# A change to a kernel

A Trainium2 kernel in Tile for eight cores. Each change is traced through the code before it is run; then its result is given, and at the end why.

## The inputs

From the reference program:

~~~python
D_MODEL = 2048
BATCH = 1
SEQ = 256
DEPTH = 2
PLE_DIM = 256
D_A = D_MODEL // 2
A_GROUPS = 8
CONV_A_WIDTH = 31
D_B = D_MODEL // 2
RG_HEADS = 8
RG_HEAD_DIM = D_B // RG_HEADS
CONV_B_WIDTH = 4
RG_C = 8.0
SB_HEADS = 16
SB_HEAD_DIM = D_MODEL // SB_HEADS
BLOCK_Q = 128
D_FF = 4 * D_MODEL
N_EVEN = (DEPTH + 1) // 2
N_ODD = DEPTH // 2
EPS = 1e-6
D_IN_REC = 2 * D_A + 2 * D_B
kernel_name = "hybrid_conformer_rglru_stickbreaking_trunk"
_drawn_inputs = setup_float32
def setup_float32(seed: int = 0) -> dict:
    key = jax.random.key(0)
    ks = jax.random.split(key, 32)
    f32 = jnp.float32
    nrm = lambda k, shape, fan_in: jax.random.normal(k, shape, f32) * (fan_in ** -0.5)
    gain = lambda k, shape: 1.0 + 0.05 * jax.random.normal(k, shape, f32)
    small = lambda k, shape: 0.02 * jax.random.normal(k, shape, f32)
    a_c = jax.random.uniform(ks[16], (N_EVEN, D_B), f32, 0.9, 0.999)
    a0 = a_c ** (1.0 / RG_C)
    rg_lambda = jnp.log(a0) - jnp.log1p(-a0)
    return {
        "x": jax.random.normal(ks[0], (BATCH, SEQ, D_MODEL), f32),
        "p": jax.random.normal(ks[1], (DEPTH, BATCH, SEQ, PLE_DIM), f32),
        "norm_mix_g": gain(ks[2], (DEPTH, D_MODEL)),
        "norm_mlp_g": gain(ks[3], (DEPTH, D_MODEL)),
        "norm_ple_g": gain(ks[4], (DEPTH, D_MODEL)),
        "norm_f_g": gain(ks[5], (D_MODEL,)),
        "w_in_rec": nrm(ks[6], (N_EVEN, D_MODEL, D_IN_REC), D_MODEL),
        "conv_a_w": nrm(ks[7], (N_EVEN, CONV_A_WIDTH, D_A), CONV_A_WIDTH),
        "conv_a_b": small(ks[8], (N_EVEN, D_A)),
        "ln_a_g": gain(ks[9], (N_EVEN, D_A)),
        "ln_a_b": small(ks[10], (N_EVEN, D_A)),
        "conv_b_w": nrm(ks[11], (N_EVEN, CONV_B_WIDTH, D_B), CONV_B_WIDTH),
        "conv_b_b": small(ks[12], (N_EVEN, D_B)),
        "w_rg_a": nrm(ks[13], (N_EVEN, RG_HEADS, RG_HEAD_DIM, RG_HEAD_DIM), RG_HEAD_DIM),
        "b_rg_a": small(ks[14], (N_EVEN, D_B)),
        "w_rg_x": nrm(ks[15], (N_EVEN, RG_HEADS, RG_HEAD_DIM, RG_HEAD_DIM), RG_HEAD_DIM),
        "b_rg_x": small(ks[17], (N_EVEN, D_B)),
        "rg_lambda": rg_lambda,
        "w_out_rec": nrm(ks[18], (N_EVEN, D_A + D_B, D_MODEL), D_A + D_B),
        "w_qkv": nrm(ks[19], (N_ODD, D_MODEL, 3 * D_MODEL), D_MODEL),
        "w_o_attn": nrm(ks[20], (N_ODD, D_MODEL, D_MODEL), D_MODEL),
        "w_mlp_up": nrm(ks[21], (DEPTH, D_MODEL, D_FF), D_MODEL),
        "w_mlp_down": nrm(ks[22], (DEPTH, D_FF, D_MODEL), D_FF),
        "w_ple_proj": nrm(ks[23], (DEPTH, PLE_DIM, D_MODEL), PLE_DIM),
        "w_ple_gate": nrm(ks[24], (DEPTH, D_MODEL, D_MODEL), D_MODEL),
    }
def setup_float32(seed=0):
    import zlib
    import numpy as np
    out = dict(_drawn_inputs(seed))
    spreads = {}
    factors = {'norm_ple_g': 7.326, 'conv_a_b': 3.157, 'ln_a_b': 6.832, 'b_rg_a': 52.824, 'b_rg_x': 29.04}
    for name, (base, spread) in spreads.items():
        noise = np.random.default_rng([zlib.crc32(name.encode()), seed]).standard_normal(out[name].shape)
        drawn = base * np.exp(spread * noise) if base else spread * noise
        out[name] = __import__('jax').numpy.asarray(drawn.astype(out[name].dtype))
    for name, factor in factors.items():
        out[name] = (out[name] * factor).astype(out[name].dtype)
    return out
def setup_inputs():
    return {k: jnp.asarray(v).astype(jnp.bfloat16) for k, v in setup_float32(0).items()}
~~~

## The kernel

This version passes the check below.

~~~python
from concourse import mybir
import concourse.bass as bass
from concourse import masks
ACT = mybir.ActivationFunctionType
ALU = mybir.AluOpType
AX = mybir.AxisListType
BF = mybir.dt.bfloat16
F32 = mybir.dt.float32
C8 = ("core_a", "core_b", "hbm")
G8 = [list(range(8))]
EPS = 1e-6
def input_shard_spec():
    return {
        "x": (None, None, "core_a"),
        "norm_mix_g": (None, "core_a"),
        "w_in_rec": (None, "core_a", ("core_b", "hbm")),
        "norm_mlp_g": (None, C8),
        "norm_ple_g": (None, C8),
        "norm_f_g": (C8,),
        "conv_a_w": (None, None, C8),
        "conv_a_b": (None, C8),
        "ln_a_g": (None, C8),
        "ln_a_b": (None, C8),
        "conv_b_w": (None, None, C8),
        "conv_b_b": (None, C8),
        "w_rg_a": (None, C8, None, None),
        "b_rg_a": (None, C8),
        "w_rg_x": (None, C8, None, None),
        "b_rg_x": (None, C8),
        "rg_lambda": (None, C8),
        "w_out_rec": (None, None, C8),
        "w_o_attn": (None, None, C8),
        "w_mlp_up": (None, None, C8),
        "w_ple_proj": (None, None, C8),
        "w_ple_gate": (None, None, C8),
    }
class K:
    def __init__(self, tc, ins, outs, pools, cc):
        self.tc, self.nc, self.ins, self.outs = tc, tc.nc, ins, outs
        self.p, self.pmm, self.ptp, self.psm, self.pacc = pools
        self.cc = cc
        self.wq = []
        self.gate = None
        self.stream = []
        self.semi = 0
    def t(self, shape, dt, name, tag=None):
        return self.p.tile(shape, dt, name=name, tag=tag or name)
    def ps(self, name, dt=F32, pool=None):
        pool = pool or self.pmm
        n = 512 if dt == F32 else 1024
        return pool.tile([128, n], dt, name=name, tag=pool.name)
    def mm(self, out, lhsT, rhs, first=True, last=True):
        return self.nc.tensor.matmul(out, lhsT=lhsT, rhs=rhs, start=first, stop=last)
    def after(self, d, prev):
        self.tc.add_manual_dep(
            d.ins, prev.ins.name,
            mybir.DependencyInfo(mybir.DependencyClass.Sync, mybir.DependencyReason.DATA),
            reason="weight stream order")
    def wload(self, out, in_, inflight=4):
        d = self.nc.sync.dma_start(out=out, in_=in_)
        if self.gate is not None:
            self.after(d, self.gate)
        if len(self.wq) >= inflight:
            self.after(d, self.wq[-inflight])
        self.wq.append(d)
        return d
    def add(self, name, tag, shape, src, store, pieces=4):
        st = {}
        kk = shape[1] // pieces
        for i in range(pieces):
            def go(i=i):
                if i == 0:
                    st["w"] = self.t(shape, BF, name, tag=tag) if tag is None or isinstance(tag, str) else tag
                    store.append(st["w"])
                a, b = i * kk, (i + 1) * kk
                self.wload(st["w"][:, a:b], src(a, b) if callable(src) else src[:, a:b])
            self.stream.append(go)
    def extra(self, fn):
        self.stream.append(fn)
    def pump(self, n):
        for _ in range(min(n, len(self.stream))):
            self.stream.pop(0)()
    def wload2(self, out, in_, n=4):
        kk = out.shape[1] // n
        for i in range(n):
            self.wload(out[:, i * kk:(i + 1) * kk], in_[:, i * kk:(i + 1) * kk])
    def sem(self):
        s = self.cc.sems[self.semi]
        self.semi += 1
        return s
    def gather(self, dst, src):
        s = self.sem()
        inc = self.cc.remote_dma_broadcast_einops(dst, src, remote_sem=s, repeat="R p f -> S p R f")
        self.cc.wait_inc(s, inc, acquire=[dst])
    def a2a(self, dst, src):
        s = self.sem()
        inc = self.cc.remote_dma_broadcast_einops(dst, src, remote_sem=s, rearrange="R p S f -> S p R f")
        self.cc.wait_inc(s, inc, acquire=[dst])
def kernel(tc, ins, outs):
    nc = tc.nc
    with (
        tc.sbuf_pool(name="sb", bufs=1) as p,
        tc.tile_pool(name="mm", bufs=4, space=bass.MemoryType.PSUM) as pmm,
        tc.tile_pool(name="tp", bufs=1, space=bass.MemoryType.PSUM) as ptp,
        tc.tile_pool(name="sm", bufs=1, space=bass.MemoryType.PSUM) as psm,
        tc.tile_pool(name="acc", bufs=2, space=bass.MemoryType.PSUM) as pacc,
    ):
        def mk(shape, dt, name):
            return p.tile(shape, dt, name=name, tag=name)
        XA = [mk([128, 8, 256], BF, f"xa{h}") for h in range(2)]
        XB = [mk([128, 8, 256], BF, f"xb{h}") for h in range(2)]
        RS = [mk([128, 8, 256], BF, f"rs{h}") for h in range(2)]
        BW = mk([128, 16, 256], BF, "bw")
        WQ = [mk([128, 16, 256], BF, f"wq{i}") for i in range(2)]
        P0 = mk([128, 8, 256], BF, "p0")
        XST = mk([128, 8, 2], F32, "xst")
        LNS = [mk([128, 8, 2], F32, f"lns{h}") for h in range(2)]
        ST = {(n, h): mk([128, 8, 1], F32, f"st{n}{h}") for n in ("h1", "h2", "h3", "h4", "h5", "h6") for h in range(2)}
        shared = [t[:] for t in XA + XB + RS + LNS + WQ + [BW, P0, XST]] + [t[:] for t in ST.values()]
        with tc.collective(replica_groups=G8, shared_outs=shared, sems=44) as cc:
            with tc.manual_schedule():
                body(K(tc, ins, outs, (p, pmm, ptp, psm, pacc), cc), XA, XB, RS, LNS, ST, BW, WQ, P0, XST)
def body(k, XA, XB, RS, LNS, ST, BW, WQ, P0, XST):
    nc, tc, ins = k.nc, k.tc, k.ins
    V, A, P, T = nc.vector, nc.scalar, nc.gpsimd, nc.tensor
    H2 = range(2)
    x = ins["x"]
    xn = k.t([128, 2, 1024], BF, "xn", tag="wqkv2")
    lam = k.t([128, 1], BF, "lam")
    prow0 = k.t([8, 128], BF, "prow0")
    prowA = k.t([35, 128], BF, "prowA")
    k.wload(xn[:, 0, :], x[0, 0:128, :])
    A.dma_start(out=lam[:], in_=ins["rg_lambda"].rearrange("o n -> n o"))
    A.dma_start(out=prow0[:], in_=ins["norm_mix_g"][0, :].rearrange("(r n) -> r n", n=128))
    A.dma_start(out=prowA[0:31, :], in_=ins["conv_a_w"][0])
    k.wload(xn[:, 1, :], x[0, 128:256, :])
    A.dma_start(out=prowA[31:35, :], in_=ins["conv_b_w"][0])
    identb = k.t([128, 128], BF, "identb")
    identf = k.t([128, 128], F32, "identf")
    onesb = k.t([128, 1], BF, "onesb")
    onesc = k.t([128, 1], F32, "onesc")
    onesm = k.t([128, 256], F32, "onesm")
    lneps = k.t([128, 2], F32, "lneps")
    mlow = k.t([128, 128], F32, "mlow")
    mupp = k.t([128, 128], F32, "mupp")
    masks.make_identity(nc, identb[:])
    wcount = [0]
    def warmup(n):
        wcount[0] += 1
        warm = k.ps(f"warm{wcount[0]}", F32, k.psm)
        for _ in range(n):
            k.mm(warm[:, 0:128], identb[:], identb[:])
    warmup(10)
    V.tensor_copy(identf[:], identb[:])
    V.memset(onesb[:], 1.0)
    V.memset(onesc[:], 1.0)
    V.memset(onesm[:], 1.0)
    V.memset(lneps[:, 0:1], 0.0)
    V.memset(lneps[:, 1:2], EPS / 8)
    neghalf = k.t([128, 1], F32, "neghalf")
    negone = k.t([128, 1], F32, "negone")
    V.memset(neghalf[:], -0.5)
    V.memset(negone[:], -1.0)
    yaP = k.t([128, 30 + 256], BF, "yaP")
    xrP = k.t([128, 4 + 256], BF, "xrP")
    V.memset(yaP[:, 0:30], 0.0)
    V.memset(xrP[:, 0:4], 0.0)
    winv = ins["w_in_rec"][0].rearrange("(k q) n -> q k n", q=128)
    win = [WQ[i][:].rearrange("p a b -> p (a b)").rearrange("p (k n) -> p k n", k=4) for i in H2]
    for kk in range(8):
        k.wload(win[kk // 4][:, kk % 4, :], winv[:, kk, :])
    pid = nc.sync.partition_id()
    own = (pid % 4) * 256
    prowB = k.t([6, 128], BF, "prowB")
    prowG = k.t([10, 128], BF, "prowG")
    xo = k.t([128, 2, 256], BF, "xo")
    pn = k.t([128, 2, 2, 256], BF, "pn", tag="jk")
    wpj = [k.t([128, 2, 256], BF, f"wpj{l}") for l in range(2)]
    wrg = k.t([128, 2, 128], BF, "wrg")
    gfb = k.t([128, 256], BF, "gfb")
    for i, nme in enumerate(["conv_a_b", "ln_a_g", "ln_a_b", "conv_b_b", "b_rg_a", "b_rg_x"]):
        P.dma_start(out=prowB[i:i + 1, :], in_=ins[nme][:, :])
    nc.sync.dma_start(out=prowG[8:10, :], in_=ins["norm_mix_g"][1, bass.ds(own, 256)].rearrange("(c n) -> c n", n=128))
    nc.sync.dma_start(out=wrg[:, 0, :], in_= ins["w_rg_a"][0, 0])
    nc.sync.dma_start(out=wrg[:, 1, :], in_= ins["w_rg_x"][0, 0])
    def wcol(src, name, store, tag=None):
        k.add(name, tag, [128, 16, 256], src.rearrange("(k q) n -> q k n", q=128), store)
    def wup(l, store):
        for j in range(4):
            k.add(f"up{l}_{j}", f"up{j}", [128, 16, 256], ins["w_mlp_up"][l].rearrange("(k q) n -> q k n", q=128)[:, :, j * 256:(j + 1) * 256], store)
    def wdown0(store):
        v = ins["w_mlp_down"][0].rearrange("(k q) n -> q k n", q=128)
        for j in range(4):
            k.add(f"dn0_{j}", f"dn{j}", [128, 8, 512], lambda a, b, j=j: v[:, bass.ds(pid * 8 + a, b - a), j * 512:(j + 1) * 512], store)
    def wdown1(store):
        v = ins["w_mlp_down"][1].rearrange("(R u q) n -> q R u n", R=8, q=128)
        for j in range(4):
            k.add(f"dn1_{j}", f"dn{j}", [128, 16, 256], lambda a, b, j=j: v[:, a % 8:a % 8 + b - a, 2 * j + a // 8, bass.ds(pid * 256, 256)], store)
    wout, up, dn, wg, wqkv, wo = [], ([], []), ([], []), [], [], []
    wcol(ins["w_out_rec"][0], "wout", wout, tag=BW)
    k.extra(lambda: nc.sync.dma_start(out=xo[:], in_=x[0, :, bass.ds(own, 256)].rearrange("(h t) n -> t h n", t=128)))
    wup(0, up[0])
    wdown0(dn[0])
    wcol(ins["w_ple_gate"][0], "wg0", wg)
    for l in range(2):
        k.extra(lambda l=l: k.wload(pn[:, l], ins["p"][l, 0].rearrange("(h t) n -> t h n", t=128)))
        k.extra(lambda l=l: k.wload(wpj[l][:], ins["w_ple_proj"][l].rearrange("(k q) n -> q k n", q=128)))
    qkvv = ins["w_qkv"][0].rearrange("(k q) (g n) -> q k g n", q=128, g=3)
    for g in range(3):
        k.add(f"wqkv{g}", WQ[g] if g < 2 else None, [128, 16, 256], qkvv[:, :, g, bass.ds(pid * 256, 256)], wqkv)
    wcol(ins["w_o_attn"][0], "wo", wo)
    wup(1, up[1])
    wdown1(dn[1])
    wcol(ins["w_ple_gate"][1], "wg1", wg, tag=BW)
    c8 = k.t([128, 2], F32, "c8")
    xs = k.t([128, 4], F32, "xs")
    xsp = k.t([128, 2], F32, "xsp")
    rx = k.t([128, 2], F32, "rx")
    junk = P0[:].rearrange("p r n -> p (r n)")
    junk2 = k.t([128, 512], BF, "junk2", tag="part1")
    A.activation(c8[:, 0:1], lam[:], ACT.Softplus, scale=-1.0)
    def xsq(h):
        A.activation(junk[:, 0:512], xn[:, h, 0:512], ACT.Square, scale=8192 ** -0.5, accum_out=xs[:, 2 * h:2 * h + 1])
    def xstat(h):
        V.scalar_tensor_tensor(junk2[:], xn[:, h, 512:1024], 1.0 / 8192, xn[:, h, 512:1024], op0=ALU.mult, op1=ALU.mult, accum_out=xs[:, 2 * h + 1:2 * h + 2])
    xsq(0)
    for h in H2:
        xstat(h)
    groups = [(V, 0, 4), (A, 4, 4)]
    pxt = [k.ps(f"pxt{b}", BF, k.pacc) for b in H2]
    def xtrans(h):
        for b, (_, k0, n) in enumerate(groups):
            for i in range(n):
                kk = k0 + i
                T.transpose(pxt[b][:, i * 256 + h * 128:i * 256 + h * 128 + 128], xn[:, h, kk * 128:(kk + 1) * 128], identb[:])
    g0 = k.t([128, 8], F32, "g0")
    parAb = k.t([128, 35], BF, "parAb")
    pt = k.ps("pt0", BF, k.ptp)
    xtrans(0)
    T.transpose(pt[:, 0:8], prow0[:], identb[0:8, 0:8])
    xtrans(1)
    pt2 = k.ps("pt2", BF, k.psm)
    T.transpose(pt2[:, 0:35], prowA[:], identb[0:35, 0:35])
    V.tensor_copy(g0[:], pt[:, 0:8])
    dga = k.t([128, 31, 128], BF, "dga", tag="wo")
    dgb = k.t([128, 4, 128], BF, "dgb")
    dgt = k.t([128, 2], BF, "dgt")
    def diags(dst, a, n):
        P.affine_select(out=dst, in_=parAb[:, a:a + n].unsqueeze(2).to_broadcast([128, n, 128]), compare_op=ALU.is_equal, fill=0.0, base=0, pattern=[[0, n], [-1, 128]], channel_multiplier=1)
    xT = k.t([128, 8, 256], BF, "xT", tag="wg0")
    for i in range(4):
        for b, (e, k0, n) in enumerate(groups):
            kk = k0 + i
            src = pxt[b][:, i * 256:(i + 1) * 256]
            if e is V:
                V.tensor_scalar(xT[:, kk, :], src, g0[:, kk:kk + 1], None, op0=ALU.mult)
            else:
                A.activation(xT[:, kk, :], src, ACT.Copy, scale=g0[:, kk:kk + 1])
    xsq(1)
    V.tensor_copy(parAb[:], pt2[:, 0:35])
    for h in H2:
        V.scalar_tensor_tensor(xsp[:, h:h + 1], xs[:, 2 * h:2 * h + 1], EPS / 8, xs[:, 2 * h + 1:2 * h + 2], op0=ALU.add, op1=ALU.add)
    k.gather(XST[:], xsp[:])
    diags(dgb[:], 31, 4)
    diags(dga[:, 0:16], 0, 16)
    V.tensor_reduce(xs[:, 0:2], XST[:].rearrange("p r s -> p s r"), op=ALU.add, axis=AX.X)
    P.tensor_tensor(rx[:], xs[:, 0:2], neghalf[:].to_broadcast([128, 2]), op=ALU.pow)
    diags(dga[:, 16:31], 16, 15)
    V.tensor_scalar(c8[:, 1:2], c8[:, 0:1], -4.0, None, op0=ALU.mult)
    V.tensor_scalar(c8[:, 0:1], c8[:, 0:1], 4.0, None, op0=ALU.mult)
    A.activation(dgt[:, 1:2], lam[:], ACT.Exp, scale=0.0)
    def bcast(val, name, n=1, pool=None):
        pb = k.ps("pb_" + name, F32, pool or k.psm)
        for i in range(n):
            k.mm(pb[:, i * 128:(i + 1) * 128], val[:, i:i + 1].to_broadcast([128, 128]), identf[:])
        return pb
    pu = [[k.ps(f"pu{h}{c}") for c in range(2)] for h in H2]
    upay = k.t([128, 2, 8, 128], BF, "upay", tag="dn3")
    UR = [RS[h][:].rearrange("p r n -> p (r n)")[:, 0:1024].rearrange("p (r n) -> p r n", r=8) for h in H2]
    def umm(h, kk):
        for c in range(2):
            k.mm(pu[h][c][:], xT[:, kk, h * 128:(h + 1) * 128], win[kk // 4][:, kk % 4, c * 512:(c + 1) * 512], kk == 0, kk == 7)
    def usend(h):
        A.activation(upay[:, h, 4:8, :].rearrange("p s n -> p (s n)"), pu[h][1][:], ACT.Copy, scale=rx[:, h:h + 1])
        k.gate = V.tensor_scalar(upay[:, h, 0:4, :].rearrange("p s n -> p (s n)"), pu[h][0][:], rx[:, h:h + 1], None, op0=ALU.mult)
        s = k.sem()
        inc = k.cc.remote_dma_broadcast_einops(UR[h], upay[:, h], remote_sem=s, rearrange="R p S f -> S p R f")
        k.cc.wait_inc(s, inc, acquire=[UR[h]])
    k.pump(2)
    for h, kk in ((0, 0), (1, 0), (0, 1), (1, 1), (0, 2), (1, 2), (0, 3), (1, 3), (0, 4), (0, 5), (1, 4), (0, 6), (0, 7)):
        umm(h, kk)
    usend(0)
    k.pump(3)
    parB = k.t([128, 6], F32, "parB")
    parG = k.t([128, 10], F32, "parG")
    parH = k.t([128, 6], F32, "parH")
    pt = k.ps("pt1", BF, k.ptp)
    T.transpose(pt[:, 0:6], prowB[:], identb[0:6, 0:6])
    V.tensor_copy(parB[:], pt[:, 0:6])
    V.tensor_scalar(parH[:], parB[:], 0.5, None, op0=ALU.mult)
    for kk in range(5, 7):
        umm(1, kk)
    def pc(i):
        return parB[:, i:i + 1] if i < 6 else parG[:, i - 6:i - 5]
    ya = [k.t([128, 128], F32, f"ya{h}") for h in H2]
    yq = [k.t([128, 128], BF, f"yq{h}") for h in H2]
    lnp = [k.t([128, 2], F32, f"lnp{h}") for h in H2]
    buf = {n: k.t([128, 256], F32, n, tag=t) for n, t in (("sg", "as0"), ("xcf", "ap0"), ("sA", "am1"), ("sB", "gk1"), ("th", "gk0"), ("gq", "gt1"), ("gr", "gt0"), ("hs", "ap1"), ("rg1", "as1"))}
    rg0 = k.t([128, 256], F32, "rg0", tag="part0")
    xcb = k.t([128, 256], BF, "xcb")
    hc = [slice(0, 128), slice(128, 256)]
    def B(n, h):
        return buf[n][:, hc[h]]
    pra, prr, pcb, pca, pgt = {}, {}, {}, {}, {}
    def recv(h):
        prr[h] = k.ps(f"prr{h}", F32, k.pacc)
        pra[h] = k.ps(f"pra{h}", F32, k.pacc)
        def turned(dst, g):
            for i in range(2):
                k.mm(dst, UR[h][:, g + 4 * i, :], identb[:], i == 0, i == 1)
        turned(prr[h][:, 0:128], 2)
        V.tensor_copy(xrP[:, 4 + h * 128:132 + h * 128], prr[h][:, hc[0]])
        turned(pra[h][:, 128:256], 1)
        turned(pra[h][:, 0:128], 0)
        turned(pra[h][:, 256:384], 3)
        A.activation(B("sg", h), pra[h][:, 128:256], ACT.Tanh, scale=0.5)
    def gated(h):
        V.scalar_tensor_tensor(yaP[:, 30 + h * 128:158 + h * 128], B("sg", h), 1.0, pra[h][:, 0:128], op0=ALU.add, op1=ALU.mult)
    def conv_b(h):
        pcb[h] = k.ps(f"pcb{h}")
        for i in range(4):
            k.mm(pcb[h][:, 0:128], dgb[:, i, :], xrP[:, h * 128 + i + 1:h * 128 + i + 129], i == 0, i == 3)
        V.tensor_scalar(xcb[:, hc[h]], pcb[h][:, 0:128], pc(3), None, op0=ALU.add)
        A.copy(B("gr", h), pra[h][:, 256:384])
        A.activation(B("xcf", h), pcb[h][:, 0:128], ACT.Identity, scale=0.5, bias=parH[:, 3:4])
    def conv_a(h, a, b):
        if a == 0:
            pca[h] = k.ps(f"pca{h}")
        for i in range(a, b):
            k.mm(pca[h][:, 0:128], dga[:, i, :], yaP[:, h * 128 + i:h * 128 + i + 128], i == 0, i == 30)
    def gates(h):
        ps = k.ps(f"pgt{h}")
        for j in range(2):
            k.mm(ps[:, hc[j]], wrg[:, j, :], xcb[:, hc[h]])
        A.activation(rg0[:, hc[h]], ps[:, hc[0]], ACT.Tanh, scale=0.5, bias=parH[:, 4:5])
        A.activation(B("sA", h), rg0[:, hc[h]], ACT.Exp, scale=c8[:, 1:2], bias=c8[:, 1:2])
        A.activation(B("th", h), rg0[:, hc[h]], ACT.Tanh, scale=c8[:, 0:1], bias=c8[:, 0:1])
        A.activation(B("rg1", h), ps[:, hc[1]], ACT.Tanh, scale=0.5, bias=parH[:, 5:6])
    def gelu_a(h):
        V.scalar_tensor_tensor(B("gq", h), B("gr", h), 0.044715, B("gr", h), op0=ALU.mult, op1=ALU.mult)
        V.scalar_tensor_tensor(B("gq", h), B("gq", h), 1.0, B("gr", h), op0=ALU.add, op1=ALU.mult)
    def gelu_t(h):
        A.activation(B("gq", h), B("gq", h), ACT.Tanh, scale=0.7978845608028654)
    def lru(h):
        V.tensor_tensor(B("sB", h), B("sA", h), B("sA", h), op=ALU.mult)
        V.scalar_tensor_tensor(B("th", h), B("sB", h), 1.0, B("th", h), op0=ALU.add, op1=ALU.mult)
        V.scalar_tensor_tensor(B("xcf", h), B("rg1", h), 1.0, B("xcf", h), op0=ALU.add, op1=ALU.mult)
    def root(h):
        A.activation(dgt[:, 1:2], lam[:], ACT.Sqrt, scale=0.0)
        A.activation(B("th", h), B("th", h), ACT.Sqrt)
        A.activation(dgt[:, 0:1], lam[:], ACT.Exp, scale=0.0)
    def scan(h):
        V.tensor_tensor(B("xcf", h), B("xcf", h), B("th", h), op=ALU.mult)
        V.tensor_tensor_scan(B("hs", h), B("sA", h), B("xcf", h), buf["hs"][:, 127:128] if h else 0.0, op0=ALU.mult, op1=ALU.add)
    ypay = [k.t([128, 2, 128], BF, f"ypay{h}", tag=f"pay{h}") for h in H2]
    def ymul(h):
        V.scalar_tensor_tensor(B("gr", h), B("gq", h), 1.0, B("gr", h), op0=ALU.add, op1=ALU.mult)
        V.scalar_tensor_tensor(ypay[h][:, 1, :], B("gr", h), 0.5, B("hs", h), op0=ALU.mult, op1=ALU.mult)
    def conv_ev(h):
        V.tensor_scalar(ya[h][:], pca[h][:, 0:128], 0.5, pc(0), op0=ALU.mult, op1=ALU.add)
        V.tensor_tensor(yq[h][:], ya[h][:], ya[h][:], op=ALU.mult)
    def ln_send(h):
        pl = k.ps(f"pls{h}")
        k.mm(pl[:, 0:1], ya[h][:], onesc[:])
        k.mm(pl[:, 1:2], yq[h][:], onesb[:])
        k.gate = V.scalar_tensor_tensor(lnp[h][:], pl[:, 0:2], 1.0 / 1024, lneps[:], op0=ALU.mult, op1=ALU.add)
        k.gather(LNS[h][:], lnp[h][:])
    s_ = [k.t([128, 2], F32, f"lnr{h}") for h in H2]
    q_ = [k.t([128, 1], F32, f"lnq{h}") for h in H2]
    m_ = [k.t([128, 1], F32, f"lnm{h}") for h in H2]
    z_ = [k.t([128, 128], F32, f"lnz{h}") for h in H2]
    pln = {}
    lnv = [k.t([128, 128], F32, f"lnv{h}", tag=f"hT{h}b") for h in H2]
    def ln_col(h, i, val, pool):
        pln[h, i] = k.ps(f"pln{h}{i}", F32, pool)
        k.mm(pln[h, i][:, 0:128], val.to_broadcast([128, 128]), identf[:])
    def ln_a(h):
        V.tensor_reduce(s_[h][:], LNS[h][:].rearrange("p r s -> p s r"), op=ALU.add, axis=AX.X)
        V.scalar_tensor_tensor(m_[h][:], s_[h][:, 0:1], s_[h][:, 0:1], s_[h][:, 1:2], op0=ALU.mult, op1=ALU.subtract)
        V.tensor_scalar(m_[h][:], m_[h][:], -1.0, EPS, op0=ALU.mult, op1=ALU.max)
        P.tensor_tensor(q_[h][:], m_[h][:], neghalf[:], op=ALU.pow)
        ln_col(h, 0, s_[h][:, 0:1], k.ptp)
    def ln_b(h):
        ln_col(h, 1, q_[h][:, 0:1], k.psm)
    def ln_z(h):
        z = z_[h]
        V.tensor_tensor(z[:], z[:], pln[h, 1][:, 0:128], op=ALU.mult)
        A.activation(B("sg", h), z[:], ACT.Tanh, bias=parH[:, 2:3], scale=parH[:, 1:2])
    def ln_c(h):
        V.tensor_tensor(z_[h][:], ya[h][:], pln[h, 0][:, 0:128], op=ALU.subtract)
    def ln_o(h):
        z, v = z_[h], lnv[h]
        V.tensor_scalar(v[:], z[:], parH[:, 1:2], parH[:, 2:3], op0=ALU.mult, op1=ALU.add)
        k.gate = V.scalar_tensor_tensor(ypay[h][:, 0, :], B("sg", h), 1.0, v[:], op0=ALU.add, op1=ALU.mult)
    def ysend(h):
        k.gather(XA[h][:], ypay[h][:].rearrange("p c t -> p (c t)"))
    umm(1, 7)
    usend(1)
    k.pump(6)
    recv(0)
    gated(0)
    P.dma_start(out=prowG[0:4, :], in_=ins["norm_mlp_g"].rearrange("l (c n) -> (l c) n", n=128))
    P.dma_start(out=prowG[4:8, :], in_=ins["norm_ple_g"].rearrange("l (c n) -> (l c) n", n=128))
    masks.make_lower_triangular(nc, mlow[:], 1.0, diag=False)
    conv_b(0)
    conv_a(0, 0, 10)
    gates(0)
    conv_a(0, 10, 24)
    gelu_a(0)
    gelu_t(0)
    recv(1)
    lru(0)
    conv_a(0, 24, 31)
    gated(1)
    conv_ev(0)
    root(0)
    conv_b(1)
    ln_send(0)
    k.pump(2)
    conv_a(1, 0, 8)
    gates(1)
    scan(0)
    ymul(0)
    conv_a(1, 8, 26)
    ln_a(0)
    ln_c(0)
    conv_a(1, 26, 31)
    ln_b(0)
    conv_ev(1)
    ln_z(0)
    ln_send(1)
    hT = [k.t([128, 2, 128], F32, f"hT0_{h}", tag=f"hT{h}a") for h in H2]
    pto = k.ps("pto", BF, k.pacc)
    for h in H2:
        for c in range(2):
            T.transpose(pto[:, h * 256 + c * 128:h * 256 + (c + 1) * 128], xo[:, h, c * 128:(c + 1) * 128], identb[:])
    pt = k.ps("pt3", BF, k.pacc)
    T.transpose(pt[:, 0:10], prowG[:], identb[0:10, 0:10])
    ln_o(0)
    ysend(0)
    k.pump(2)
    warmup(20)
    lru(1)
    root(1)
    ln_a(1)
    gelu_a(1)
    gelu_t(1)
    V.tensor_copy(hT[0][:].rearrange("p c t -> p (c t)"), pto[:, 0:256])
    V.tensor_copy(parG[:], pt[:, 0:10])
    ln_c(1)
    ln_b(1)
    scan(1)
    ymul(1)
    ln_z(1)
    ln_o(1)
    ysend(1)
    k.pump(2)
    V.tensor_copy(hT[1][:].rearrange("p c t -> p (c t)"), pto[:, 256:512])
    V.tensor_scalar(mupp[:], mlow[:], -1.0, 1.0, op0=ALU.mult, op1=ALU.add)
    pT = [k.t([128, 2, 256], BF, f"pT{l}") for l in range(2)]
    projT = k.t([128, 2, 256], F32, "projT")
    projK = k.t([128, 2, 256], F32, "projK")
    projG = k.t([128, 2, 256], F32, "projG")
    def p_trans(l):
        pt = k.ps(f"ptp{l}", BF, k.ptp)
        for c in range(2):
            for h in H2:
                T.transpose(pt[:, c * 256 + h * 128:c * 256 + h * 128 + 128], pn[:, l, h, c * 128:(c + 1) * 128], identb[:])
        V.tensor_copy(pT[l][:].rearrange("p c t -> p (c t)"), pt[:, 0:512])
    def p_proj(l):
        ps = k.ps(f"pj{l}")
        for j in range(2):
            for kk in range(2):
                if l == 0:
                    k.mm(ps[:, j * 256:(j + 1) * 256], wpj[0][:, kk, j * 128:(j + 1) * 128], pT[0][:, kk, :], kk == 0, kk == 1)
                else:
                    k.mm(ps[:, j * 256:(j + 1) * 256], pT[1][:, kk, j * 128:(j + 1) * 128], wpj[1][:, kk, :], kk == 0, kk == 1)
        A.copy((projT, projK)[l][:].rearrange("p c t -> p (c t)"), ps[:, 0:512])
    def p_gain():
        for h in H2:
            V.tensor_tensor(projG[:, h, :], projK[:, h, :], gfb[:], op=ALU.mult)
    GM = {"h1": 6, "h2": 10, "h3": 14, "h4": 8, "h5": 12}
    def scaled(h, nm):
        hg = k.t([128, 2, 128], F32, f"hg{nm}{h}", tag=f"hg{h}")
        for c in range(2):
            A.activation(hg[:, c, :], hT[h][:, c, :], ACT.Copy, scale=pc(GM[nm] + c))
        return hg
    def send_c(h, nm, c, delta, dst, hg, st):
        if c == 0:
            st["pay"] = k.t([128, 2, 128], BF, f"pay{nm}{h}", tag=f"pay{h}")
            st["new"] = k.t([128, 2, 128], F32, f"hT{nm}{h}", tag=f"hT{h}" + ("b" if nm in ("h1", "h3", "h5") else "a"))
            st["sq"] = k.t([128, 2, 128], BF, f"sq{nm}{h}", tag=f"sq{h}")
        pay, new, sq = st["pay"], st["new"], st["sq"]
        d = V.scalar_tensor_tensor(pay[:, c, :], delta, pc(GM[nm] + c), hg[:, c, :], op0=ALU.mult, op1=ALU.add)
        if c == 0:
            k.gate = d
        else:
            k.gather(dst[:], pay[:].rearrange("p c t -> p (c t)"))
        V.tensor_tensor(new[:, c, :], delta, hT[h][:, c, :], op=ALU.add)
        d = A.activation(sq[:, c, :], new[:, c, :], ACT.Square)
        if c == 1:
            hT[h] = new
            sqs[h] = sq, d
    def send(h, nm, delta, dst, hg):
        st = {}
        for c in range(2):
            send_c(h, nm, c, delta[c], dst, hg, st)
    sqs = [None, None]
    def stats(h, nm):
        sq, k.gate = sqs[h]
        pl = k.ps(f"pst{nm}{h}", F32, k.psm)
        for c in range(2):
            k.mm(pl[:, 0:1], sq[:, c, :], onesb[:], c == 0, c == 1)
        sp = k.t([128, 1], F32, f"sp{nm}{h}", tag=f"sp{h}")
        V.tensor_scalar(sp[:], pl[:, 0:1], 1.0 / 2048, EPS / 8, op0=ALU.mult, op1=ALU.add)
        k.gather(ST[nm, h][:], sp[:])
    hls = {}
    def tokpow(h, nm, e, name):
        m = k.t([128, 1], F32, f"ms{nm}{h}", tag=f"ms{h}")
        V.tensor_reduce(m[:], ST[nm, h][:].rearrange("p r s -> p (r s)"), op=ALU.add, axis=AX.X)
        r = k.t([128, 1], F32, f"{name}{nm}{h}", tag=f"{name}{h}")
        P.tensor_tensor(r[:], m[:], (neghalf if e == -0.5 else negone)[:], op=ALU.pow)
        hl = k.t([128, 2], BF, f"{name}hl{nm}{h}", tag=f"{name}hl{h}")
        P.tensor_copy(hl[:, 0:1], r[:])
        P.tensor_tensor(hl[:, 1:2], r[:], hl[:, 0:1], op=ALU.subtract)
        hls[h, nm] = hl
        return r
    def rstd_of(h, nm):
        return tokpow(h, nm, -0.5, "rstd")
    def bc_sb(val, h, nm):
        pb = k.ps("pb_" + nm + str(h), F32, k.psm)
        for i in range(2):
            k.mm(pb[:, 0:128], hls[h, nm][:, i:i + 1].to_broadcast([128, 128]), identb[:], i == 0, i == 1)
        b = k.t([128, 128], F32, f"bc{nm}{h}", tag=f"bc{h}")
        A.copy(b[:], pb[:, 0:128])
        return b
    def bc3(b, n):
        return b[:].unsqueeze(1).to_broadcast([128, n, 128])
    def colmm(h, w, X, name, mid=None):
        ps = [k.ps(f"{name}{c}") for c in range(2)]
        for c in range(2):
            for kk in range(16):
                k.mm(ps[c][:, 0:128], w[:, kk, c * 128:(c + 1) * 128], X(kk), kk == 0, kk == 15)
                if mid and c == 1 and kk == 7:
                    mid()
        return [q[:, 0:128] for q in ps]
    def xk(buf, h):
        return lambda kk: buf[h][:, kk // 2, (kk % 2) * 128:(kk % 2) * 128 + 128]
    def xy(buf, h):
        return lambda kk: buf[h][:, kk % 8, (kk // 8) * 128:(kk // 8) * 128 + 128]
    hid = {}
    def upu(l, h, u, mid=None):
        X = xk(XB, h)
        if (l, h) not in hid:
            hid[l, h] = k.t([128, 8, 128], BF, f"hid{l}{h}", tag=f"hid{h}")
        j, m = divmod(u, 2)
        ps = k.ps(f"pup{l}{h}{u}")
        for kk in range(16):
            k.mm(ps[:, 0:128], up[l][j][:, kk, m * 128:(m + 1) * 128], X(kk), kk == 0, kk == 15)
            if kk == 7 and mid:
                mid()
        r = k.t([128, 128], F32, f"rel{l}{h}{u}", tag=f"rel{u % 2}")
        A.activation(r[:], ps[:, 0:128], ACT.Relu)
        V.tensor_tensor(hid[l, h][:, u, :], r[:], r[:], op=ALU.mult)
    part = {}
    evac = {}
    prev = {}
    def dnu(l, h, u, mid=None):
        if (l, h) not in part:
            part[l, h] = P0[:].rearrange("p r n -> p (r n)").rearrange("p (m t) -> p m t", m=16) if h == 0 else k.t([128, 16, 128], BF, f"part{l}{h}", tag=f"part{h}")
        j, o = u // 2, (u % 2) * 2
        w = lambda m, kk: dn[l][j][:, kk, (o + m) * 128:(o + m + 1) * 128]
        if u == 0:
            pss = [k.ps(f"pdn{l}{h}{u}{m}") for m in range(2)]
            for m, kk in [(0, i) for i in range(7)] + [(1, i) for i in range(7)] + [(0, 7), (1, 7)]:
                k.mm(pss[m][:, 0:128], w(m, kk), hid[l, h][:, kk, :], kk == 0, kk == 7)
            for m in range(2):
                V.tensor_tensor(part[l, h][:, m, :], pss[m][:, 0:128], inv[h][:], op=ALU.mult)
            return
        ps = k.ps(f"pdn{l}{h}{u}")
        for m in range(2):
            for kk in range(8):
                k.mm(ps[:, m * 128:(m + 1) * 128], w(m, kk), hid[l, h][:, kk, :], kk == 0, kk == 7)
            if m == 0 and mid:
                mid()
        prev[l, h] = evac.get((l, h))
        evac[l, h] = V.tensor_tensor(part[l, h][:, 2 * u:2 * u + 2, :], ps[:, 0:256].rearrange("p (m t) -> p m t", m=2), bc3(inv[h], 2), op=ALU.mult)
    HG = [[BW[:, 0:8, :], BW[:, 8:16, :], RS[0][:, :, :], P0[:, :, :]],
          [WQ[i][:, c * 8:(c + 1) * 8, :] for i in range(2) for c in range(2)]]
    acc = {}
    def hsend(h, j):
        k.gather(HG[h][j], hid[1, h][:, 2 * j:2 * j + 2, :].rearrange("p u t -> p (u t)"))
    def dcol(h, j, c):
        if (h, c) not in acc:
            acc[h, c] = k.ps(f"pD{h}{c}", F32, k.pacc)
        for i in range(16):
            R, u = i % 8, i // 8
            k.mm(acc[h, c][:, 0:128], dn[1][j][:, i, c * 128:(c + 1) * 128], HG[h][j][:, R, u * 128:(u + 1) * 128], j == 0 and i == 0, j == 3 and i == 15)
        if j == 3:
            t = k.t([128, 128], F32, f"dl{h}{c}", tag=f"lnz{c}")
            V.tensor_tensor(t[:], acc[h, c][:, 0:128], inv[h][:], op=ALU.mult)
            if c == 0:
                acc[h] = {}
            send_c(h, "h5", c, t[:], XA[h], hg5[h], acc[h])
    hg5 = {}
    def rs_send(l, h):
        k.gate = prev[l, h]
        k.a2a(RS[h][:], part[l, h][:, :, :].rearrange("p (r c) t -> p r (c t)", r=8))
    def rs_sum(l, h):
        ps = [k.ps(f"prs{l}{h}{c}") for c in range(2)]
        for c in range(2):
            for r in range(8):
                k.mm(ps[c][:, 0:128], identb[:], RS[h][:, r, c * 128:(c + 1) * 128], r == 0, r == 7)
        return [q[:, 0:128] for q in ps]
    vals = {}
    def prep(h, nm, e=-0.5):
        vals[h, nm] = tokpow(h, nm, e, "rstd" if e == -0.5 else "inv")
    def stage_B(h):
        hg = scaled(h, "h1")
        ps = colmm(h, wout[0], xy(XA, h), f"pB{h}")
        send(h, "h1", ps, XB[h], hg)
    inv = {}
    def invb(h, nm):
        inv[h] = bc_sb(vals[h, nm], h, nm)
    def after_mlp(l, h, nm):
        hg = scaled(h, nm)
        ps = rs_sum(l, h)
        send(h, nm, ps, XA[h], hg)
    rbs = {}
    def rb(h, nm):
        r = vals[h, nm]
        rbs[h, nm] = (r, bc_sb(r, h, nm))
    def stage_gate0(h):
        hg = scaled(h, "h3")
        prep(h, "h2")
        ps = colmm(h, wg[0], xk(XA, h), f"pE{h}", mid=lambda: rb(h, "h2"))
        t = k.t([128, 2, 128], F32, f"gt{h}")
        b = rbs[h, "h2"][1]
        for c in range(2):
            V.tensor_tensor(t[:, c, :], ps[c], b[:], op=ALU.mult)
            A.activation(t[:, c, :], t[:, c, :], ACT.Sigmoid)
        for c in range(2):
            V.tensor_tensor(t[:, c, :], t[:, c, :], projT[:, c, h * 128:(h + 1) * 128], op=ALU.mult)
        send(h, "h3", [t[:, 0, :], t[:, 1, :]], XB[h], hg)
    qT = [k.t([128, 2, 128], BF, f"qT{h}") for h in H2]
    kT = k.t([128, 2, 256], BF, "kT")
    vv = [k.t([128, 256], BF, f"vv{h}") for h in H2]
    def stage_q(h):
        prep(h, "h3")
        psq = colmm(h, wqkv[0], xk(XB, h), f"pq{h}")
        rb(h, "h3")
        for c in range(2):
            V.tensor_tensor(qT[h][:, c, :], psq[c], rbs[h, "h3"][1][:], op=ALU.mult)
    def stage_k(h):
        psk = colmm(h, wqkv[1], xk(XB, h), f"pk{h}")
        for c in range(2):
            V.tensor_tensor(kT[:, c, h * 128:(h + 1) * 128], psk[c], rbs[h, "h3"][1][:], op=ALU.mult)
    pvs = {}
    def stage_v(h, a, b):
        X = xk(XB, h)
        if a == 0:
            pvs[h] = k.ps(f"pv{h}")
        for kk in range(a, b):
            k.mm(pvs[h][:, 0:256], X(kk), wqkv[2][:, kk, :], kk == 0, kk == 15)
        if b == 16:
            A.activation(vv[h][:], pvs[h][:, 0:256], ACT.Copy, scale=rbs[h, "h3"][0][:])
    att = {}
    def attn_scores(h):
        nk = (h + 1) * 128
        ps = k.ps(f"pz{h}")
        for c in range(2):
            k.mm(ps[:, c * nk:(c + 1) * nk], qT[h][:, c, :], kT[:, c, 0:nk])
        s = k.t([128, 2, nk], F32, f"as{h}")
        m = k.t([128, 2, nk], F32, f"am{h}")
        sc = 1.0 / 128 ** 0.5
        z = ps[:, 0:2 * nk]
        A.activation(m[:].rearrange("p c n -> p (c n)"), z, ACT.Sigmoid, scale=-sc)
        A.activation(s[:].rearrange("p c n -> p (c n)"), z, ACT.Sigmoid, scale=sc)
        d = slice(nk - 128, nk)
        V.tensor_tensor(m[:, :, d], m[:, :, d], bc3(mupp, 2), op=ALU.max)
        V.tensor_tensor(s[:, :, d], s[:, :, d], bc3(mlow, 2), op=ALU.mult)
        pr = k.t([128, 2, nk], F32, f"ap{h}")
        V.memset(pr[:, :, nk - 1:nk], 1.0)
        for c in range(2):
            V.tensor_tensor_scan(pr[:, c, 0:nk - 1][:, ::-1], m[:, c, 1:nk][:, ::-1], onesm[:, 0:nk - 1], 1.0, op0=ALU.mult, op1=ALU.mult)
        w = k.t([128, 2, nk], BF, f"aw{h}")
        V.tensor_tensor(w[:], s[:], pr[:], op=ALU.mult)
        att[h] = w
    def attn_wt(h):
        w = att[h]
        nb = h + 1
        pt = k.ps(f"pwt{h}", BF, k.ptp)
        for c in range(2):
            for b in range(nb):
                o = (c * nb + b) * 128
                T.transpose(pt[:, o:o + 128], w[:, c, b * 128:(b + 1) * 128], identb[:])
        wT = k.t([128, 2 * nb, 128], BF, f"wT{h}")
        k.gate = A.copy(wT[:].rearrange("p b t -> p (b t)"), pt[:, 0:2 * nb * 128])
        att[h] = wT
    def attn_out(h):
        wT = att[h]
        nb = h + 1
        po = k.ps(f"po{h}")
        for c in range(2):
            for b in range(nb):
                k.mm(po[:, c * 128:(c + 1) * 128], vv[b][:, c * 128:(c + 1) * 128], wT[:, c * nb + b, :], b == 0, b == nb - 1)
        pay = k.t([128, 2, 128], BF, f"opay{h}", tag=f"pay{h}")
        V.tensor_copy(pay[:].rearrange("p c t -> p (c t)"), po[:, 0:256])
        k.gather(XA[h][:], pay[:].rearrange("p c t -> p (c t)"))
    def stage_wo(h):
        hg = scaled(h, "h4")
        ps = colmm(h, wo[0], xk(XA, h), f"pH{h}")
        send(h, "h4", ps, XB[h], hg)
    h5 = [None, None]
    h5g = [None, None]
    def turn(h):
        pt = k.ps(f"ph5{h}", F32, k.ptp)
        for c in range(2):
            T.transpose(pt[:, c * 128:(c + 1) * 128], hT[h][:, c, :], identf[:])
        h5[h] = k.t([128, 256], F32, f"h5{h}")
        A.copy(h5[h][:], pt[:, 0:256])
        h5g[h] = k.t([128, 256], F32, f"h5g{h}")
        V.tensor_tensor(h5g[h][:], h5[h][:], gfb[:], op=ALU.mult)
    def stage_gate1(h):
        X = xk(XA, h)
        s = k.t([128, 256], F32, f"gk{h}")
        u = k.t([128, 256], F32, f"as{h}_k", tag=f"as{h}")
        pay = k.t([128, 256], BF, f"fpay{h}", tag=f"pay{h}")
        sp = k.t([128, 3], F32, f"sp6{h}")
        jk = k.t([128, 256], BF, f"jk{h}", tag="jk")
        prep(h, "h5")
        r = vals[h, "h5"]
        def tail(c):
            cs = slice(c * 128, (c + 1) * 128)
            V.tensor_tensor(s[:, cs], s[:, cs], projK[:, h, cs], op=ALU.mult)
            V.tensor_tensor(s[:, cs], s[:, cs], h5[h][:, cs], op=ALU.add)
        for c in range(2):
            cs = slice(c * 128, (c + 1) * 128)
            ps = k.ps(f"pK{h}{c}")
            for kk in range(16):
                k.mm(ps[:, 0:128], X(kk), wg[1][:, kk, cs], kk == 0, kk == 15)
            A.activation(s[:, cs], ps[:, 0:128], ACT.Sigmoid, scale=r[:])
            V.tensor_tensor(u[:, cs], s[:, cs], projG[:, h, cs], op=ALU.mult)
            V.tensor_tensor(pay[:, cs], u[:, cs], h5g[h][:, cs], op=ALU.add)
            if c == 0:
                tail(0)
        k.gather(XB[h][:], pay[:])
        tail(1)
        return h, s, sp, jk
    def gate1_stats(h, s, sp, jk):
        for c in range(2):
            cs = slice(c * 128, (c + 1) * 128)
            A.activation(jk[:, cs], s[:, cs], ACT.Square, scale=2048 ** -0.5, accum_out=sp[:, c:c + 1])
        V.scalar_tensor_tensor(sp[:, 2:3], sp[:, 0:1], EPS / 8, sp[:, 1:2], op0=ALU.add, op1=ALU.add)
        k.gather(ST["h6", h][:], sp[:, 2:3])
    def finish(h):
        r = rstd_of(h, "h6")
        o = P0[:].rearrange("p r n -> p (r n)") if h == 0 else k.t([128, 2048], BF, f"o{h}", tag=f"part{h}")
        for c in range(4):
            cs = slice(c * 512, (c + 1) * 512)
            V.tensor_scalar(o[:, cs], XB[h][:, c * 2:(c + 1) * 2, :].rearrange("p r n -> p (r n)"), r[:], None, op0=ALU.mult)
            (A if c % 2 else nc.sync).dma_start(out=k.outs[0][0, h * 128:(h + 1) * 128, cs], in_=o[:, cs])
    def U(l, h, *us, mid=None):
        for i, u in enumerate(us):
            upu(l, h, u, mid if i == len(us) - 1 else None)
    def D(l, h, *us, mid=None):
        for i, u in enumerate(us):
            dnu(l, h, u, mid if i == len(us) - 1 else None)
    def st(h, nm):
        return lambda: stats(h, nm)
    stage_B(0)
    k.pump(1)
    stage_B(1)
    A.activation(dgt[:, 1:2], lam[:], ACT.Sigmoid)
    k.pump(26)
    warmup(6)
    U(0, 0, 0, mid=st(0, "h1"))
    U(0, 0, 1, 2, mid=st(1, "h1"))
    U(0, 0, 3)
    prep(0, "h1", -1.0)
    U(0, 0, 4)
    prep(1, "h1", -1.0)
    U(0, 0, 5)
    invb(0, "h1")
    U(0, 0, 6)
    invb(1, "h1")
    U(0, 0, 7)
    D(0, 0, 0, 1)
    U(0, 1, 0)
    D(0, 0, 2, 3)
    U(0, 1, 1)
    D(0, 0, 4, 5)
    U(0, 1, 2)
    D(0, 0, 6, 7)
    rs_send(0, 0)
    P.dma_start(out=gfb[:], in_=ins["norm_f_g"].rearrange("(o n) -> o n", o=1).to_broadcast([128, 256]))
    k.pump(4)
    U(0, 1, 3, 4, 5)
    after_mlp(0, 0, "h2")
    p_trans(0)
    U(0, 1, 6, 7, mid=st(0, "h2"))
    k.pump(8)
    p_proj(0)
    D(0, 1, 0)
    stage_gate0(0)
    D(0, 1, 1, 2)
    stats(0, "h3")
    k.pump(12)
    D(0, 1, 3)
    stage_q(0)
    stage_k(0)
    stage_v(0, 0, 4)
    attn_scores(0)
    stage_v(0, 4, 16)
    D(0, 1, 4)
    attn_wt(0)
    D(0, 1, 5)
    attn_out(0)
    k.pump(1)
    D(0, 1, 6, 7)
    rs_send(0, 1)
    k.pump(1)
    p_trans(1)
    warmup(6)
    p_proj(1)
    stage_wo(0)
    after_mlp(0, 1, "h2")
    warmup(8)
    stats(0, "h4")
    warmup(8)
    stats(1, "h2")
    k.pump(7)
    U(1, 0, 0, 1)
    hsend(0, 0)
    stage_gate0(1)
    prep(0, "h4", -1.0)
    U(1, 0, 2, 3)
    stats(1, "h3")
    hsend(0, 1)
    k.pump(10)
    U(1, 0, 4)
    p_gain()
    stage_q(1)
    stage_k(1)
    stage_v(1, 0, 4)
    attn_scores(1)
    stage_v(1, 4, 16)
    U(1, 0, 5)
    hsend(0, 2)
    U(1, 0, 6)
    attn_wt(1)
    U(1, 0, 7)
    attn_out(1)
    hsend(0, 3)
    k.pump(2)
    dcol(0, 0, 0)
    dcol(0, 0, 1)
    dcol(0, 1, 0)
    stage_wo(1)
    dcol(0, 1, 1)
    dcol(0, 2, 0)
    stats(1, "h4")
    k.pump(100)
    dcol(0, 2, 1)
    invb(0, "h4")
    hg5[0] = scaled(0, "h5")
    U(1, 1, 0, 1)
    hsend(1, 0)
    U(1, 1, 2, 3)
    hsend(1, 1)
    prep(1, "h4", -1.0)
    dcol(0, 3, 0)
    dcol(0, 3, 1)
    U(1, 1, 4, 5)
    hsend(1, 2)
    stats(0, "h5")
    turn(0)
    invb(1, "h4")
    U(1, 1, 6, 7)
    hsend(1, 3)
    g1 = stage_gate1(0)
    hg5[1] = scaled(1, "h5")
    dcol(1, 0, 0)
    gate1_stats(*g1)
    dcol(1, 0, 1)
    dcol(1, 1, 0)
    dcol(1, 1, 1)
    finish(0)
    dcol(1, 2, 0)
    dcol(1, 2, 1)
    dcol(1, 3, 0)
    dcol(1, 3, 1)
    warmup(10)
    stats(1, "h5")
    turn(1)
    warmup(14)
    g1 = stage_gate1(1)
    gate1_stats(*g1)
    finish(1)
~~~

## The check

Each version is built for the chip and then run in the instruction-level simulator with its race detector on. The run must end, and the outputs must be finite and agree with the reference within bounds. A version can fail by a data race, a semaphore race, a deadlock, NaN or inf, wrong values, a read of memory that it has not written, or a refusal by the build. The simulator fills memory that was never written with NaN and refuses most reads of bytes that still belong to an earlier tile. Tile gives a tile its slot at its first write; tiles of one tag take their slots in the order in which the code first writes them, while other ready work may be reordered; a deadlock over slots is found when the kernel is built.

## Change 1, to the kernel above

~~~diff
--- before.py
+++ after.py
@@ -166,11 +166,9 @@
     V.memset(yaP[:, 0:30], 0.0)
     V.memset(xrP[:, 0:4], 0.0)
     winv = ins["w_in_rec"][0].rearrange("(k q) n -> q k n", q=128)
-    win = [WQ[i][:].rearrange("p a b -> p (a b)").rearrange("p (k n) -> p k n", k=4) for i in H2]
+    win = [k.t([128, 4, 1024], BF, f"win{i}", tag=f"up{i + 2}") for i in H2]
     for kk in range(8):
         k.wload(win[kk // 4][:, kk % 4, :], winv[:, kk, :])
-    pid = nc.sync.partition_id()
-    own = (pid % 4) * 256
     prowB = k.t([6, 128], BF, "prowB")
     prowG = k.t([10, 128], BF, "prowG")
     xo = k.t([128, 2, 256], BF, "xo")
@@ -180,11 +178,15 @@
     gfb = k.t([128, 256], BF, "gfb")
     for i, nme in enumerate(["conv_a_b", "ln_a_g", "ln_a_b", "conv_b_b", "b_rg_a", "b_rg_x"]):
         P.dma_start(out=prowB[i:i + 1, :], in_=ins[nme][:, :])
-    nc.sync.dma_start(out=prowG[8:10, :], in_=ins["norm_mix_g"][1, bass.ds(own, 256)].rearrange("(c n) -> c n", n=128))
-    nc.sync.dma_start(out=wrg[:, 0, :], in_= ins["w_rg_a"][0, 0])
-    nc.sync.dma_start(out=wrg[:, 1, :], in_= ins["w_rg_x"][0, 0])
+    P.dma_start(out=wrg[:, 0, :], in_=ins["w_rg_a"][0, 0])
+    P.dma_start(out=wrg[:, 1, :], in_=ins["w_rg_x"][0, 0])
     def wcol(src, name, store, tag=None):
         k.add(name, tag, [128, 16, 256], src.rearrange("(k q) n -> q k n", q=128), store)
+    wout, up, dn, wg, wqkv, wo = [], ([], []), ([], []), [], [], []
+    wcol(ins["w_out_rec"][0], "wout", wout, tag=BW)
+    k.pump(3)
+    pid = nc.sync.partition_id()
+    own = (pid % 4) * 256
     def wup(l, store):
         for j in range(4):
             k.add(f"up{l}_{j}", f"up{j}", [128, 16, 256], ins["w_mlp_up"][l].rearrange("(k q) n -> q k n", q=128)[:, :, j * 256:(j + 1) * 256], store)
@@ -196,8 +198,7 @@
         v = ins["w_mlp_down"][1].rearrange("(R u q) n -> q R u n", R=8, q=128)
         for j in range(4):
             k.add(f"dn1_{j}", f"dn{j}", [128, 16, 256], lambda a, b, j=j: v[:, a % 8:a % 8 + b - a, 2 * j + a // 8, bass.ds(pid * 256, 256)], store)
-    wout, up, dn, wg, wqkv, wo = [], ([], []), ([], []), [], [], []
-    wcol(ins["w_out_rec"][0], "wout", wout, tag=BW)
+    k.extra(lambda: nc.sync.dma_start(out=prowG[8:10, :], in_=ins["norm_mix_g"][1, bass.ds(own, 256)].rearrange("(c n) -> c n", n=128)))
     k.extra(lambda: nc.sync.dma_start(out=xo[:], in_=x[0, :, bass.ds(own, 256)].rearrange("(h t) n -> t h n", t=128)))
     wup(0, up[0])
     wdown0(dn[0])
@@ -216,7 +217,7 @@
     xs = k.t([128, 4], F32, "xs")
     xsp = k.t([128, 2], F32, "xsp")
     rx = k.t([128, 2], F32, "rx")
-    junk = P0[:].rearrange("p r n -> p (r n)")
+    junk = k.t([128, 512], BF, "junk", tag="part0")
     junk2 = k.t([128, 512], BF, "junk2", tag="part1")
     A.activation(c8[:, 0:1], lam[:], ACT.Softplus, scale=-1.0)
     def xsq(h):
@@ -286,7 +287,6 @@
         s = k.sem()
         inc = k.cc.remote_dma_broadcast_einops(UR[h], upay[:, h], remote_sem=s, rearrange="R p S f -> S p R f")
         k.cc.wait_inc(s, inc, acquire=[UR[h]])
-    k.pump(2)
     for h, kk in ((0, 0), (1, 0), (0, 1), (1, 1), (0, 2), (1, 2), (0, 3), (1, 3), (0, 4), (0, 5), (1, 4), (0, 6), (0, 7)):
         umm(h, kk)
     usend(0)
@@ -338,10 +338,13 @@
             pca[h] = k.ps(f"pca{h}")
         for i in range(a, b):
             k.mm(pca[h][:, 0:128], dga[:, i, :], yaP[:, h * 128 + i:h * 128 + i + 128], i == 0, i == 30)
-    def gates(h):
-        ps = k.ps(f"pgt{h}")
-        for j in range(2):
-            k.mm(ps[:, hc[j]], wrg[:, j, :], xcb[:, hc[h]])
+    def gates(h, part=None, ps=None):
+        if part != 1:
+            ps = k.ps(f"pgt{h}")
+            for j in range(2):
+                k.mm(ps[:, hc[j]], wrg[:, j, :], xcb[:, hc[h]])
+        if part == 0:
+            return ps
         A.activation(rg0[:, hc[h]], ps[:, hc[0]], ACT.Tanh, scale=0.5, bias=parH[:, 4:5])
         A.activation(B("sA", h), rg0[:, hc[h]], ACT.Exp, scale=c8[:, 1:2], bias=c8[:, 1:2])
         A.activation(B("th", h), rg0[:, hc[h]], ACT.Tanh, scale=c8[:, 0:1], bias=c8[:, 0:1])
@@ -351,10 +354,12 @@
         V.scalar_tensor_tensor(B("gq", h), B("gq", h), 1.0, B("gr", h), op0=ALU.add, op1=ALU.mult)
     def gelu_t(h):
         A.activation(B("gq", h), B("gq", h), ACT.Tanh, scale=0.7978845608028654)
-    def lru(h):
+    def lru(h, i):
+        if i == 1:
+            V.scalar_tensor_tensor(B("xcf", h), B("rg1", h), 1.0, B("xcf", h), op0=ALU.add, op1=ALU.mult)
+            return
         V.tensor_tensor(B("sB", h), B("sA", h), B("sA", h), op=ALU.mult)
         V.scalar_tensor_tensor(B("th", h), B("sB", h), 1.0, B("th", h), op0=ALU.add, op1=ALU.mult)
-        V.scalar_tensor_tensor(B("xcf", h), B("rg1", h), 1.0, B("xcf", h), op0=ALU.add, op1=ALU.mult)
     def root(h):
         A.activation(dgt[:, 1:2], lam[:], ACT.Sqrt, scale=0.0)
         A.activation(B("th", h), B("th", h), ACT.Sqrt)
@@ -406,7 +411,7 @@
         k.gather(XA[h][:], ypay[h][:].rearrange("p c t -> p (c t)"))
     umm(1, 7)
     usend(1)
-    k.pump(6)
+    k.pump(4)
     recv(0)
     gated(0)
     P.dma_start(out=prowG[0:4, :], in_=ins["norm_mlp_g"].rearrange("l (c n) -> (l c) n", n=128))
@@ -419,16 +424,17 @@
     gelu_a(0)
     gelu_t(0)
     recv(1)
-    lru(0)
+    lru(0, 0)
     conv_a(0, 24, 31)
+    conv_ev(0)
+    lru(0, 1)
     gated(1)
-    conv_ev(0)
     root(0)
     conv_b(1)
     ln_send(0)
     k.pump(2)
     conv_a(1, 0, 8)
-    gates(1)
+    ps_g = gates(1, 0)
     scan(0)
     ymul(0)
     conv_a(1, 8, 26)
@@ -438,6 +444,7 @@
     ln_b(0)
     conv_ev(1)
     ln_z(0)
+    gates(1, 1, ps_g)
     ln_send(1)
     hT = [k.t([128, 2, 128], F32, f"hT0_{h}", tag=f"hT{h}a") for h in H2]
     pto = k.ps("pto", BF, k.pacc)
@@ -450,21 +457,21 @@
     ysend(0)
     k.pump(2)
     warmup(20)
-    lru(1)
+    lru(1, 0)
     root(1)
     ln_a(1)
+    lru(1, 1)
     gelu_a(1)
     gelu_t(1)
     V.tensor_copy(hT[0][:].rearrange("p c t -> p (c t)"), pto[:, 0:256])
     V.tensor_copy(parG[:], pt[:, 0:10])
     ln_c(1)
     ln_b(1)
+    ln_z(1)
     scan(1)
     ymul(1)
-    ln_z(1)
     ln_o(1)
     ysend(1)
-    k.pump(2)
     V.tensor_copy(hT[1][:].rearrange("p c t -> p (c t)"), pto[:, 256:512])
     V.tensor_scalar(mupp[:], mlow[:], -1.0, 1.0, op0=ALU.mult, op1=ALU.add)
     pT = [k.t([128, 2, 256], BF, f"pT{l}") for l in range(2)]
@@ -779,10 +786,11 @@
     def st(h, nm):
         return lambda: stats(h, nm)
     stage_B(0)
-    k.pump(1)
+    k.pump(2)
+    warmup(20)
     stage_B(1)
+    k.pump(27)
     A.activation(dgt[:, 1:2], lam[:], ACT.Sigmoid)
-    k.pump(26)
     warmup(6)
     U(0, 0, 0, mid=st(0, "h1"))
     U(0, 0, 1, 2, mid=st(1, "h1"))
~~~

### Trace

1. The hunks in order.
   - `win` moves from views of the shared `WQ` to tiles tagged `up2`/`up3`; the `pid`/`own` lines leave this place.
   - The `wrg` loads go to the GpSimd queue. The wout stream entries and `k.pump(3)` move ahead of `pid`.
   - The `prowG[8:10]` load becomes a stream entry, placed before the `xo` entry.
   - `junk` moves from `P0` to tag `part0`.
   - `k.pump(2)` before the `umm` loop goes.
   - `gates` and `lru` are split in two.
   - `k.pump(6)` becomes 4; `conv_ev(0)` and the `lru`, `gates` and `ln_z(1)` calls move; `k.pump(2)` after `ysend(1)` goes.
   - `k.pump(1)` becomes 2, with `warmup(20)` added; `k.pump(26)` becomes 27 and moves ahead of the dummy Sigmoid.

2. `win` as `[128, 4, 1024]` BF is 8192 bytes per partition. `up{j}` tiles `[128, 16, 256]` BF are also 8192, so the slot does not grow. Who shares it next? `up0_2` and `up0_3`, first written by pumps after `stage_B(0)`. All `umm` calls, through `umm(1, 7)`, are written earlier, and their inputs need neither tile. The slot release is therefore reachable, and no cycle forms.

3. `junk` is `[128, 512]` BF, 1024 bytes. `rg0`, also tagged `part0`, is `[128, 256]` F32, 1024 bytes. First writes come in order: `xsq(0)`, `xsq(1)`, then `gates(0)`. `junk` is only an ACTIVATE output and has no later reader. `part0` receives no other tile, because `part` and `o` use `P0` when `h == 0`. This closes.

4. The `wrg` loads are plain bf16 copies, legal on the GpSimd queue, and precede `gates(0)`. `WQ` is now first written by the `wqkv` loads, and `stage_q` reads it only after them.

5. Split gates: `ps_g = gates(1, 0)` takes a bank of `mm`, four deep. First writes run pcb1, pls0, pca1, pgt1, pls1. The next user after pgt1 is `pls1`, which can reuse pcb1's slot; `conv_b(1)` has read pcb1 by then. `gates(1, 1, ps_g)` reads pgt1 before `ln_send(1)`, so pgt1 is still live. This closes.

6. Split lru: `lru(0, 1)` reads `rg1` and `xcf` after `gates(0)`. `lru(1, 1)` follows `gates(1, 1)` and precedes `scan(1)`. `lru(1, 0)` needs `sA` and `th` of half 1, written in `gates(1, 1)`, which now stands before `ln_send(1)`. `ln_z(1)` follows `ln_b(1)` and `ln_c(1)`, and `ln_o(1)` comes last. `conv_ev(0)` follows `conv_a(0, 24, 31)`, so pca0 is complete. Every writer stands ahead of its reader.

7. Stream positions after the change. `prowG` adds one entry, and each `add` makes four.
   - wout 1–4, prowG 5, xo 6, up0 7–22, dn0 23–38, wg0 39–42.
   - pn0 43, wpj0 44, pn1 45, wpj1 46.
   - wqkv0 47–50, wqkv1 51–54, wqkv2 55–58, wo 59–62.
   - up1_0 63–66, up1_1 67–70, up1_2 71–74, up1_3 75–78.
   - dn1_0 79–82, dn1_1 83–86, dn1_2 87–90, dn1_3 91–94, wg1 95–98.

8. Cumulative pumps before the change: 2, 5, 11, 13, 15, 17, 18, 44, 48, 56, 68, 69, 70, 77, 87, 89, then `pump(100)`. There every position from 5 on is one lower, so dn1_2 was 86–89 and exactly complete at 89.

9. Cumulative pumps after the change: 3 (early), 6 (`pump(3)`), 10 (`pump(4)`), 12, 14, 16 (`pump(2)`), 43 (`pump(27)`), 47, 55, 67, 68, 69, 76, 86, 88, then `pump(100)`. Two pumped entries fewer before and one more entry in the stream... checked at the end: 89 falls to 88 while dn1_2's last entry rises from 89 to 90.

10. Does an early consumer miss its weights?
    - `stage_B(0)` reads wout 1–4, pumped by 6. The `prowG` transpose and `xo` need 5 and 6, also pumped.
    - `U(0, ...)` and `D(0, ...)` need up to 38, with 43 pumped.
    - `p_trans(0)` needs 43, met; `p_proj(0)` needs 44, with 55 pumped; `stage_gate0(0)` needs 42.
    - `stage_q/k/v(0)` need 58, with 67 pumped. `p_proj(1)` needs 46. `stage_wo(0)` needs 62.
    - `U(1, 0, 0, 1)` needs 66 and `U(1, 0, 2, 3)` needs 70, with 76 pumped. `U(1, 0, 4)` through `U(1, 0, 7)` need up to 78, with 86 pumped.
    - All of these close.

11. The dn1 consumers come after `k.pump(2)`, at total 88. `dcol(0, 0, *)` needs 82 and `dcol(0, 1, *)` needs 86; both are met. `dcol(0, 2, 0)` stands before `k.pump(100)` and needs 87–90. Only 87 and 88 have been issued.

12. What does `dcol(0, 2, 0)` read? `for i in range(16)` with `dn[1][j][:, i, c * 128:(c + 1) * 128]`, j = 2, c = 0. The `go` of piece 0 appended the tile to `store`, so `dn[1][2]` exists and Python raises no index error. With `pieces=4` and shape[1] = 16, kk = 4. Piece 0 (87) writes rows 0–3 and piece 1 (88) rows 4–7. Trip i = 0 reads loaded row 0; i = 7 reads loaded row 7; i = 8 reads row 8, whose load is entry 89; i = 15 reads row 15, entry 90. Both are written in the code only by the later `pump(100)`.

13. Could dependency tracking pull those loads forward? They are traced after the read, so the edge runs from read to later write, and the matmul cannot wait for them. The code runs inside `tc.manual_schedule()`. The slot is tag `dn2`, held before by `dn0_2`, `[128, 8, 512]` BF, also 8192 bytes, whose bytes are in rows 8–15 of the new tile. The new tile has not written those rows, so they still hold the earlier tile's data.

14. Ranking: steps 2 to 6 leave no race, deadlock or illegal operand. The read in step 12 follows from the program order alone. The forecast is a refused read of unwritten rows 8–15 of `dn1_2` in `dcol(0, 2, 0)`, met before any output is compared.

Verdict before the run: it reads memory that it has not written, or goes out of bounds (chance of passing: 3 in 100).

### Result

The version read memory that it had not written, or went out of bounds.

~~~text
concourse.bass_interp.WorkerFailure: Worker process crashed during simulation: 2 (exit code 1), 3 (exit code 1), 5 (exit code 1), 6 (exit code 1), 7 (exit code 1), 8 (exit code 1)
Worker 2 raised RuntimeError: Attempt to read data for sbuf tensor dn1_2_2252 (id: 235) accessed memory that's potentially conflicting with
- dn0_2_749 (line 47, id: 128)
~~~

## Trying a fix

Step 12 found this: `dcol(0, 2, 0)` reads rows 8–15 of dn1_2 with only 88 entries issued. Worker 2 names that tile, `dn1_2_2252` (id 235), over `dn0_2_749` (id 128) in slot `dn2`. Entries 89 and 90 must precede it; the pump after `hsend(0, 3)` can supply them.

~~~diff
--- before.py
+++ after.py
@@ -871,5 +871,5 @@
     attn_out(1)
     hsend(0, 3)
-    k.pump(2)
+    k.pump(4)
     dcol(0, 0, 0)
     dcol(0, 0, 1)
~~~

The running count becomes 90 before the first `dcol`, so all four pieces of dn1_2 are traced before its reads and the matmuls wait for them. The two loads enter `dn2`, whose last readers, in `D(0, 1, 5)`, stand earlier, so no slot cycle forms. The later `k.pump(100)` still takes the rest, wg1 into `BW` included, after `dcol(0, 1, 1)`. A fault in the reordered first layer could still have been hidden, but none shows in the code. Chance of passing: 90 in 100.

The patched version passed the check.

The pass confirms that the two added entries close the refused read and that the check finds no second fault behind it; the patched version was not run on a chip. The patch cures the fault, because all sixteen rows are now loaded ahead of their first reader. It gives up no part of the change. Moving `k.pump(100)` ahead of `dcol(0, 2, 0)` would also serve by the code; that was not run.

## Why change 1 failed

The rule comes from the code: a load written after its reader cannot be waited for, so each row of a pieced tile needs its load ahead of the first line that reads it. Before the change the pumps reached exactly the last entry of `dn1_2`, with none to spare, and nothing in `dcol` checks that.

On a chip the matmul would take stale `dn0_2` weights in rows 8–15 and give wrong values: harm by the code, not run.

The trace in hindsight. Steps 7, 8, 11, 12 and 13 hold and decide the case; step 13 also named the earlier tile that the message names.

Step 9 is false in "Two pumped entries fewer": the pump edits are -2, +3, -2, -2, +1, +1, one fewer in all, as its own 89 to 88 shows.

Step 1 is wrong to say that `k.pump(3)` moves: the one ahead of `pid` is a new line, and the one after `usend(0)` stays, as step 9 counts them.

The clearances of steps 2 to 6 are consistent with the pass of the patched version, in which only one pump count differs; no run tested those hunks alone.

To carry over. When a change adds an entry to a counted load stream or edits its pump counts, recount the cumulative total at every consumer against the last entry that consumer reads, row by row where a tile is loaded in pieces.
